# Prompt attention interleaved with the feature projections, with the K/V page buffers rearranged over the weight slots and loaded earlier

A Trainium2 kernel in raw Bass, reviewed for correctness before it was run.

## The reference

~~~python
import math
import jax
import jax.numpy as jnp
from jax import lax
import numpy as np
D_MODEL = 1024
BATCH = 1
SEQ = 512
DEPTH = 2
DEC_BATCH = 8
DEC_SEQ = 4
PAST_LEN = 2048
PAGE_SIZE = 128
HG_HEADS = 4
HG_DK = 128
HG_DV = 128
HG_CHUNK = 64
DA_HEADS = 4
DA_DK = 64
DA_DV = 2 * DA_DK
Q_BLOCK = 128
ROPE_THETA = 500000.0
ROT_DIM = DA_DK // 4
N_GROUPS = 4
EXPERTS_PER_GROUP = 4
N_EXPERTS = N_GROUPS * EXPERTS_PER_GROUP
TOP_K_IN_GROUP = 2
EXPERT_FF = D_MODEL // 2
NORM_EPS = 1e-6
NEG = -1e30
F_MIN = 1e-30
HG_OUT = HG_HEADS * HG_DV
DA_OUT = DA_HEADS * DA_DV
MIX_WIDTH = HG_OUT + DA_OUT
_W = [HG_HEADS * HG_DK, HG_HEADS * HG_DK, HG_HEADS * HG_DV, HG_HEADS * HG_DV,
      DA_HEADS * 2 * DA_DK, DA_HEADS * 2 * DA_DK, DA_HEADS * DA_DV]
IN_SPLITS = [int(v) for v in np.cumsum(_W)[:-1]]
IN_WIDTH = int(sum(_W))
kernel_name = "hymba_hgrn2_diffattn_hmoe_step"
def rms_norm(x, w):
    xf = x.astype(jnp.float32)
    y = xf * lax.rsqrt(jnp.mean(xf * xf, axis=-1, keepdims=True) + NORM_EPS)
    return (y * w.astype(jnp.float32)).astype(x.dtype)
def rope(x, pos):
    half = ROT_DIM // 2
    inv = ROPE_THETA ** (-jnp.arange(0, ROT_DIM, 2, dtype=jnp.float32) / ROT_DIM)
    ang = pos.astype(jnp.float32)[:, None] * inv[None, :]
    cos = jnp.cos(ang)[:, None, None, :]
    sin = jnp.sin(ang)[:, None, None, :]
    xr = x[..., :ROT_DIM].astype(jnp.float32)
    x1, x2 = xr[..., :half], xr[..., half:]
    rot = jnp.concatenate([x1 * cos - x2 * sin, x2 * cos + x1 * sin], axis=-1)
    return jnp.concatenate([rot.astype(x.dtype), x[..., ROT_DIM:]], axis=-1)
def project(xn, w_in, lb, pos):
    b, t, _ = xn.shape
    z = xn @ w_in
    hq, hf, hi, hg, dq, dk, dv = jnp.split(z, IN_SPLITS, axis=-1)
    f32 = jnp.float32
    q_h = hq.reshape(b, t, HG_HEADS, HG_DK).astype(f32) * HG_DK ** -0.5
    f_raw = hf.reshape(b, t, HG_HEADS, HG_DK).astype(f32)
    f = lb + (1.0 - lb) * jax.nn.sigmoid(f_raw)
    log_f = jnp.log(jnp.maximum(f, F_MIN))
    k_h = (1.0 - lb) * jax.nn.sigmoid(-f_raw)
    i_h = hi.reshape(b, t, HG_HEADS, HG_DV).astype(f32)
    q_d = rope(dq.reshape(b, t, DA_HEADS, 2, DA_DK), pos)
    k_d = rope(dk.reshape(b, t, DA_HEADS, 2, DA_DK), pos)
    v_d = dv.reshape(b, t, DA_HEADS, DA_DV)
    return q_h, k_h, i_h, log_f, hg, q_d, k_d, v_d
def hgrn2_recurrence(q, k, v, log_f, s0):
    b, t = q.shape[:2]
    c = HG_CHUNK if t % HG_CHUNK == 0 else t
    n = t // c
    def to_chunks(a):
        return a.reshape((b, n, c) + a.shape[2:]).swapaxes(0, 1)
    tri = jnp.tril(jnp.ones((c, c), dtype=bool))[None, :, :, None, None]
    def step(s, inp):
        qc, kc, vc, gc = inp
        g = jnp.cumsum(gc, axis=1)
        o_inter = jnp.einsum('bthk,bhkv->bthv', qc * jnp.exp(g), s)
        diff = g[:, :, None] - g[:, None, :]
        decay = jnp.where(tri, jnp.exp(jnp.minimum(diff, 0.0)), 0.0)
        a = jnp.einsum('bthk,btshk,bshk->bths', qc, decay, kc)
        o_intra = jnp.einsum('bths,bshv->bthv', a, vc)
        g_last = g[:, -1]
        s_new = jnp.exp(g_last)[..., None] * s + jnp.einsum(
            'bshk,bshv->bhkv', kc * jnp.exp(g_last[:, None] - g), vc)
        return s_new, o_inter + o_intra
    xs = (to_chunks(q), to_chunks(k), to_chunks(v), to_chunks(log_f))
    s_fin, o = lax.scan(step, s0, xs)
    return o.swapaxes(0, 1).reshape(b, t, HG_HEADS, HG_DV), s_fin
def diff_attn_core(q, qpos, segs, lam):
    scale = DA_DK ** -0.5
    scores = []
    for k, v, kpos in segs:
        s = jnp.einsum('bqhcd,bkhcd->bhcqk', q, k).astype(jnp.float32) * scale
        scores.append(jnp.where(kpos[None, :] <= qpos[:, None], s, NEG))
    p = jax.nn.softmax(jnp.concatenate(scores, axis=-1), axis=-1)
    a = p[:, :, 0] - lam * p[:, :, 1]
    outs = []
    off = 0
    for k, v, kpos in segs:
        nk = k.shape[1]
        outs.append(jnp.einsum('bhqk,bkhd->bqhd', a[..., off:off + nk], v.astype(jnp.float32)))
        off += nk
    return sum(outs)
def diff_attn_prompt(q, k, v, pos, lam):
    b, s = q.shape[:2]
    nb = s // Q_BLOCK
    qb = q.reshape(b, nb, Q_BLOCK, DA_HEADS, 2, DA_DK).swapaxes(0, 1)
    starts = jnp.arange(nb, dtype=jnp.int32) * Q_BLOCK
    def blk(args):
        qblk, start = args
        qpos = start + jnp.arange(Q_BLOCK, dtype=jnp.int32)
        return diff_attn_core(qblk, qpos, [(k, v, pos)], lam)
    out = lax.map(blk, (qb, starts))
    return out.swapaxes(0, 1).reshape(b, s, DA_HEADS, DA_DV)
def hier_moe(xn, w_r1, b_r1, w_r2, b_r2, w_gate, w_up, w_down):
    b, t, d = xn.shape
    xt = xn.reshape(-1, d)
    n = xt.shape[0]
    lg1 = (xt @ w_r1 + b_r1).astype(jnp.float32)
    p1 = jax.nn.softmax(lg1, axis=-1)
    grp = jnp.argmax(lg1, axis=-1)
    p_grp = jnp.take_along_axis(p1, grp[:, None], axis=-1)[:, 0]
    lg2 = (xt @ w_r2 + b_r2).astype(jnp.float32).reshape(n, N_GROUPS, EXPERTS_PER_GROUP)
    lg2g = jnp.take_along_axis(lg2, grp[:, None, None], axis=1)[:, 0]
    top_v, top_i = lax.top_k(lg2g, TOP_K_IN_GROUP)
    w2 = jax.nn.softmax(top_v, axis=-1)
    within = jnp.einsum('nk,nke->ne', w2, jax.nn.one_hot(top_i, EXPERTS_PER_GROUP, dtype=jnp.float32))
    gates = (p_grp[:, None, None] * jax.nn.one_hot(grp, N_GROUPS, dtype=jnp.float32)[:, :, None]
             * within[:, None, :]).reshape(n, N_EXPERTS).astype(xt.dtype)
    y = jnp.zeros_like(xt)
    for e in range(N_EXPERTS):
        h = jax.nn.silu(xt @ w_gate[e]) * (xt @ w_up[e])
        y = y + (h * gates[:, e:e + 1]) @ w_down[e]
    return y.reshape(b, t, d)
def trunk_layer(h, pos, s0, past, lam, lam_init, lb, attn_norm_w, w_in, hgrn_norm_w,
                diff_norm_w, w_o, ffn_norm_w, w_r1, b_r1, w_r2, b_r2, w_gate, w_up, w_down):
    b, t, _ = h.shape
    xn = rms_norm(h, attn_norm_w)
    q_h, k_h, i_h, log_f, g_h, q_d, k_d, v_d = project(xn, w_in, lb, pos)
    o_h, s_fin = hgrn2_recurrence(q_h, k_h, i_h, log_f, s0)
    if past is None:
        o_d = diff_attn_prompt(q_d, k_d, v_d, pos, lam)
    else:
        k_past, v_past, kpos_past = past
        o_d = diff_attn_core(q_d, pos, [(k_past, v_past, kpos_past), (k_d, v_d, pos)], lam)
    g = jax.nn.sigmoid(g_h.astype(jnp.float32)).reshape(b, t, HG_HEADS, HG_DV)
    oh = rms_norm(o_h, hgrn_norm_w) * g
    od = rms_norm(o_d, diff_norm_w) * (1.0 - lam_init)
    o = jnp.concatenate([oh.reshape(b, t, HG_OUT), od.reshape(b, t, DA_OUT)], axis=-1).astype(h.dtype)
    h = h + o @ w_o
    h = h + hier_moe(rms_norm(h, ffn_norm_w), w_r1, b_r1, w_r2, b_r2, w_gate, w_up, w_down)
    k_rows = k_d.reshape(b, t, DA_HEADS, 2 * DA_DK)
    return h, k_rows, v_d, s_fin
def setup_inputs(seed: int = 0) -> dict:
    key = jax.random.key(seed)
    ks = jax.random.split(key, 24)
    f32 = jnp.float32
    n_pages = PAST_LEN // PAGE_SIZE
    n_used = DEC_BATCH * n_pages
    n_pool = n_used + n_used // 4
    def nrm(k, shape, s):
        return jax.random.normal(k, shape, f32) * s
    page_table = jax.random.permutation(ks[5], n_pool)[:n_used].reshape(DEC_BATCH, n_pages).astype(jnp.int32)
    return {
        "x_prompt": nrm(ks[0], (BATCH, SEQ, D_MODEL), 1.0),
        "x_sample": nrm(ks[1], (DEC_BATCH, DEC_SEQ, D_MODEL), 1.0),
        "cache_k": nrm(ks[2], (DEPTH, n_pool, PAGE_SIZE, DA_HEADS, 2 * DA_DK), 1.0),
        "cache_v": nrm(ks[3], (DEPTH, n_pool, PAGE_SIZE, DA_HEADS, DA_DV), 1.0),
        "state_hgrn": nrm(ks[4], (DEPTH, DEC_BATCH, HG_HEADS, HG_DK, HG_DV), 0.5),
        "page_table": page_table,
        "attn_norm_w": 1.0 + nrm(ks[6], (DEPTH, D_MODEL), 0.02),
        "w_in": nrm(ks[7], (DEPTH, D_MODEL, IN_WIDTH), D_MODEL ** -0.5),
        "hgrn_lb": nrm(ks[8], (DEPTH, HG_HEADS * HG_DK), 0.5),
        "hgrn_norm_w": 1.0 + nrm(ks[9], (DEPTH, HG_DV), 0.02),
        "diff_lambda": nrm(ks[10], (DEPTH, 4, DA_DK), 0.1),
        "diff_norm_w": 1.0 + nrm(ks[11], (DEPTH, DA_DV), 0.02),
        "w_o": nrm(ks[12], (DEPTH, MIX_WIDTH, D_MODEL), MIX_WIDTH ** -0.5),
        "ffn_norm_w": 1.0 + nrm(ks[13], (DEPTH, D_MODEL), 0.02),
        "w_r1": nrm(ks[14], (DEPTH, D_MODEL, N_GROUPS), D_MODEL ** -0.5),
        "b_r1": nrm(ks[15], (DEPTH, N_GROUPS), 0.01),
        "w_r2": nrm(ks[16], (DEPTH, D_MODEL, N_EXPERTS), D_MODEL ** -0.5),
        "b_r2": nrm(ks[17], (DEPTH, N_EXPERTS), 0.01),
        "w_gate": nrm(ks[18], (DEPTH, N_EXPERTS, D_MODEL, EXPERT_FF), D_MODEL ** -0.5),
        "w_up": nrm(ks[19], (DEPTH, N_EXPERTS, D_MODEL, EXPERT_FF), D_MODEL ** -0.5),
        "w_down": nrm(ks[20], (DEPTH, N_EXPERTS, EXPERT_FF, D_MODEL), EXPERT_FF ** -0.5),
        "final_norm_w": 1.0 + nrm(ks[21], (D_MODEL,), 0.02),
    }
def reference(x_prompt, x_sample, cache_k, cache_v, state_hgrn, page_table, attn_norm_w, w_in,
              hgrn_lb, hgrn_norm_w, diff_lambda, diff_norm_w, w_o, ffn_norm_w, w_r1, b_r1,
              w_r2, b_r2, w_gate, w_up, w_down, final_norm_w):
    b, s = x_prompt.shape[:2]
    bd, t = x_sample.shape[:2]
    n_pages = page_table.shape[1]
    past_len = n_pages * PAGE_SIZE
    pos_p = jnp.arange(s, dtype=jnp.int32)
    pos_s = past_len + jnp.arange(t, dtype=jnp.int32)
    pos_past = jnp.arange(past_len, dtype=jnp.int32)
    p_lb = jax.nn.softmax(hgrn_lb.astype(jnp.float32), axis=0)
    lb_all = jnp.cumsum(p_lb, axis=0) - p_lb[0:1]
    hp, hs = x_prompt, x_sample
    kp_l, vp_l, sp_l, ks_l, vs_l, ss_l = [], [], [], [], [], []
    for l in range(DEPTH):
        lam_init = 0.8 - 0.6 * math.exp(-0.3 * l)
        dl = diff_lambda[l].astype(jnp.float32)
        lam = jnp.exp(jnp.sum(dl[0] * dl[1])) - jnp.exp(jnp.sum(dl[2] * dl[3])) + lam_init
        lb = lb_all[l].reshape(HG_HEADS, HG_DK)
        wl = (attn_norm_w[l], w_in[l], hgrn_norm_w[l], diff_norm_w[l], w_o[l], ffn_norm_w[l],
              w_r1[l], b_r1[l], w_r2[l], b_r2[l], w_gate[l], w_up[l], w_down[l])
        s0_p = jnp.zeros((b, HG_HEADS, HG_DK, HG_DV), jnp.float32)
        hp, k_rows, v_rows, s_fin = trunk_layer(hp, pos_p, s0_p, None, lam, lam_init, lb, *wl)
        kp_l.append(k_rows)
        vp_l.append(v_rows)
        sp_l.append(s_fin)
        k_past = cache_k[l][page_table].reshape(bd, past_len, DA_HEADS, 2, DA_DK)
        v_past = cache_v[l][page_table].reshape(bd, past_len, DA_HEADS, DA_DV)
        s0_s = state_hgrn[l].astype(jnp.float32)
        hs, k_rows, v_rows, s_fin = trunk_layer(hs, pos_s, s0_s, (k_past, v_past, pos_past),
                                                lam, lam_init, lb, *wl)
        ks_l.append(k_rows)
        vs_l.append(v_rows)
        ss_l.append(s_fin)
    y_prompt = rms_norm(hp, final_norm_w)
    y_sample = rms_norm(hs, final_norm_w)
    return (y_prompt, y_sample, jnp.stack(kp_l), jnp.stack(vp_l), jnp.stack(sp_l),
            jnp.stack(ks_l), jnp.stack(vs_l), jnp.stack(ss_l))
_drawn_inputs = setup_inputs
def setup_inputs(seed=0):
    import zlib
    import numpy as np
    out = dict(_drawn_inputs(seed))
    spreads = {}
    factors = {'hgrn_norm_w': 2.831, 'b_r1': 3.037, 'b_r2': 7.903, 'final_norm_w': 2.739}
    for name, (base, spread) in spreads.items():
        noise = np.random.default_rng([zlib.crc32(name.encode()), seed]).standard_normal(out[name].shape)
        drawn = base * np.exp(spread * noise) if base else spread * noise
        out[name] = jnp.asarray(drawn.astype(out[name].dtype))
    for name, factor in factors.items():
        out[name] = (out[name] * factor).astype(out[name].dtype)
    return out
~~~

## The kernel before

This version passed the check below.

Parts that the change does not touch are left out, as marked.

~~~python
import math
from contextlib import ExitStack
import concourse.bass as bass
from concourse import mybir
import numpy as np
ALU = mybir.AluOpType
ACT = mybir.ActivationFunctionType
F32 = mybir.dt.float32
U32 = mybir.dt.uint32
I32 = mybir.dt.int32
AX = mybir.AxisListType.X
L, D, S, DB, DT = 2, 1024, 512, 8, 4
H, DK, HD = 4, 64, 128
PAST, PAGE = 2048, 128
NPG = PAST // PAGE
P = 128
NS = DB * DT
TOK = S + NS
PT = S // P
NT = PT + 1
DC = D // P
WB = 512
NE, NG, EG, FF = 16, 4, 4, 512
C = 16
NB = S // C
EPS = 1e-6
NEG = -1e30
F_MIN = 1e-30
YROWS = NE * P
THETA = 500000.0
ROT = DK // 4
HALF = TOK // 2
MAXX = 2 * TOK // P
XV = {"sel": 7, "ids": 10, "x": 12, "h": 13, "back": 18, "low": 23, "all": 28}
XP = {"ids": 1, "x": 2, "gate_up": 3, "h": 4, "y": 5, "low": 6, "all": 7}
XA = {"silu": 1, "h": 2, "y": 4}
def rows(i):
    return P if i < PT else NS
def tok(i):
    return slice(i * P, i * P + rows(i))
def constants():
    p = np.arange(P)[:, None]
    f = np.arange(P)[None, :]
    pos = np.zeros((P, NT), np.float32)
    for i in range(PT):
        pos[:, i] = np.arange(P) + i * P
# ... lines 47 to 55 left out
    blocks = {
        "ident": (p == f), "cmask": np.where(f <= p, 0.0, NEG), "ones": np.ones((P, P)),
        "tri": (p < f), "iota": np.broadcast_to(f, (P, P)),
        "cos": np.concatenate([cos, cos], -1).reshape(P, -1),
# ... lines 60 to 77 left out
        items.append(("prep", h, 0))
        items += [("band", h, d) for d in range(C)]
        items.append(("keys", h, 0))
        items += [("round", h, r) for r in range(NB // 4)]
        items += [("close", h, 0), ("merge", h, 0)]
    items += [("s_keys", 0, 0), ("s_turn", 0, 0)] + [("s_batch", 0, b) for b in range(DB)]
    items += [("norm", 0, n) for n in range(H + 1)]
    return items
def weight_plan():
    plan = []
    for l in range(L):
        plan += [("in", l, j, (2, 3, 0, 1)[j % 4]) for j in range(7)]
        plan += [("out", l, n, n) for n in range(2)]
        for e in range(NE):
            for k in range(3):
                plan.append((("gate", "up", "down")[k], l, e, (2, 3, 4, 5, 0, 1)[(3 * e + k) % 6]))
    where, count = {}, [0] * 6
    for what, l, j, slot in plan:
        count[slot] += 1
        where[(what, l, j)] = (slot, count[slot])
    return plan, where
SPLITS = (4, 5, 6, 1, 2, 0, 3)
def build(nc, t_in, t_out):
    cst_np, at = constants()
    items = hgrn_items()
    plan, where = weight_plan()
    ctx = ExitStack()
    with ctx:
        def sb(name, n, dt=F32):
            return ctx.enter_context(nc.sbuf_tensor(name, [P, n], dt))
        def sem(name):
            return ctx.enter_context(nc.semaphore(name))
        bank = [ctx.enter_context(nc.psum_tensor(f"bank{i}", [P, 512], F32)) for i in range(8)]
        hid_a = sb("hid", NT * D)
        xT_a = sb("xT", DC * TOK)
        w_a = sb("wslots", 4 * 4096)
        h_a = sb("hgrn", 5 * H * TOK)
        t_a = sb("heads", 2 * H * S + NT * WB)
# ... lines 116 to 119 left out
        oT = xT
        def con(name, r=P):
            o, n = at[name]
            return cst[0:r, o:o + n]
        ident, ones, iota = con("ident"), con("ones"), con("iota")
        cosT = con("cos").rearrange("p (i n) -> p i n", i=NT)
        sinT = con("sin").rearrange("p (i n) -> p i n", i=NT)
        smask = con("smask").rearrange("p (b n) -> p b n", b=DB)
        def wslot(s):
            return w_a[:, 4096 * s:4096 * (s + 1)] if s < 4 else h_a[:, 4096 * (s - 4):4096 * (s - 3)]
        def weights(key, chunks):
            return wslot(where[key][0]).rearrange("p (c n) -> p c n", c=chunks)
        kpage = [w_a[:, 512 * s:512 * (s + 1)].rearrange("p (h n) -> p h n", h=H) for s in range(8)]
        vquad = [w_a[:, 4096 + 2048 * v:6144 + 2048 * v].rearrange("p (j h n) -> p j h n", j=4, h=H) for v in range(5)]
        NK, NV = len(kpage), len(vquad)
        hv = h_a[:, :].rearrange("p (k h n) -> p k h n", k=5, h=H)
        f_h, k_h, q_h, i_h, g_h = (hv[:, k] for k in range(5))
        def blk(a, h):
            return a[:, h, 0:S].rearrange("p (b c) -> p b c", c=C)
        qT = t_a[:, 0:2048].rearrange("p (h n) -> p h n", h=H)
        kT = t_a[:, 2048:4096].rearrange("p (h n) -> p h n", h=H)
        vtok = t_a[:, 4096:4096 + NT * WB].rearrange("p (i n) -> p i n", i=NT)
        xn = [m_a[:, 1024 * i:1024 * (i + 1)] for i in range(2)]
        junk = m_a[:, 2048:3072]
        qkt = [m_a[:, 3072 + 512 * i:3584 + 512 * i] for i in range(3)]
        e_p = [[m_a[:, 1024 * i + 512 * c:1024 * i + 512 * (c + 1)] for c in range(2)] for i in range(2)]
        aT = [m_a[:, 2048 + 512 * i:2560 + 512 * i] for i in range(2)]
        od = m_a[:, 3072:5120].rearrange("p (i n) -> p i n", i=PT)
        odsq = m_a[:, 5120:5248]
        NR = 9
        ev = [m_a[:, 512 * i:512 * (i + 1)] for i in range(2)]
        pv_ = [m_a[:, 1024 + 512 * i:1536 + 512 * i] for i in range(2)]
        FQ = 2048
# ... lines 153 to 158 left out
        f15 = m_a[:, 6272:6304]
        ktb = [a.rearrange("p (j h n) -> p j h n", j=4, h=H) for a in (w_a[:, 14336:16384], t_a[:, 0:2048])]
        scr = [t_a[:, 2048 + 512 * i:2560 + 512 * i] for i in range(6)]
        ptq = [t_a[:, 5120 + 512 * i:5632 + 512 * i].rearrange("p (j n) -> p j n", j=4) for i in range(2)]
# ... lines 163 to 255 left out
        xn_d = nc.dram_tensor("xn_scratch", [TOK, D], F32, kind="Internal").ap()
        y_d = nc.dram_tensor("y_scratch", [YROWS + 1, D], F32, kind="Internal").ap()
# ... lines 258 to 300 left out
        NPAR = 12
        NQ = DB * NPG // 4
        SLOTS = DB * NPG + 11
# ... lines 304 to 308 left out
        def vn(g):
            return 5 * (g // 4) + g % 4
        def last_use(key):
            what, l, j = key
            if what == "in":
# ... lines 314 to 332 left out
        def _(sp):
            with nc.allow_non_contiguous_dma(reason="small parameter columns"):
# ... lines 335 to 342 left out
                def load_w(n):
                    what, l, j, slot = plan[n]
                    cnt = where[(what, l, j)][1]
                    if cnt > 1:
                        before = next(k for k, v in where.items() if v == (slot, cnt - 1))
                        sp.wait_ge(*last_use(before))
                    if what == "in":
                        src = t_in["w_in"][l, :, SPLITS[j] * WB:(SPLITS[j] + 1) * WB]
# ... lines 351 to 367 left out
                sp.dma_start(brt[:, :, 0:NG], t_in["b_r1"].rearrange("(o l) n -> o l n", o=1).to_broadcast([P, L, NG])).then_inc(par, 16)
                sp.dma_start(brt[:, :, NG:], t_in["b_r2"].rearrange("(o l) n -> o l n", o=1).to_broadcast([P, L, NE])).then_inc(par, 16)
                sp.dma_start(ptab[0:1, :], t_in["page_table"].rearrange("(o b) j -> o (b j)", o=1)).then_inc(par, 16)
                for n in range(1, 4):
                    load_w(n)
                sp.wait_ge(par, 16 * NPAR)
                per = len(plan) // L
                for l in range(L):
                    for j in range(4 if l == 0 else 0, 7):
                        if l and j == 1:
                            sp.wait_ge(yg_in[NT - 1], 32 * l)
                        load_w(l * per + j)
                    sp.wait_ge(*last_use(("in", l, 6)))
                    def load_page(p, dst, cache, done):
                        page = sp.value_load(ptab[0:1, p:p + 1], min_val=0, max_val=t_in["cache_k"].shape[1] - 1)
                        sp.dma_start(dst.rearrange("p h n -> p (h n)"),
                                     cache[l, bass.ds(page, 1)].rearrange("o p h n -> (o p) (h n)")).then_inc(done, 16)
                    for g in range(NQ + 1):
                        for p in range(4 * g, min(4 * g + 4, DB * NPG)):
                            if p >= NK:
                                sp.wait_ge(kt_ps, l * DB * NPG + p - NK + 1)
                            load_page(p, kpage[p % NK], t_in["cache_k"], kl[p % NK])
                        if g:
                            v = l * NQ + g - 1
                            if g - 1 >= NV:
                                sp.wait_ge(pv_ps, vn(v - NV) + 1)
                            for j in range(4):
                                load_page(4 * (g - 1) + j, vquad[v % NV][:, j], t_in["cache_v"], vl[v % NV])
                    sp.wait_ge(kt_ps, (l + 1) * DB * NPG)
                    load_w(l * per + 7)
                    sp.wait_ge(pv_ps, (l + 1) * 5 * DB)
                    load_w(l * per + 8)
                    for q in range(3 * NE):
                        if q == 2:
                            sp.wait_ge(o_ok, 6 * (l + 1))
                        load_w(l * per + 9 + q)
                    def extra(t):
# ... lines 405 to 410 left out
                        sp.wait_ge(xp[l], t * XP["all"] + XP["y"])
                    sp.wait_ge(*last_use(("down", l, NE - 2)))
                    extra_tiles(sp, l + 1, extra)
                sp.wait_ge(moe_add, 10 * L)
                sp.dma_start(xT_a[:, 0:D], t_in["final_norm_w"].rearrange("(o n) -> o n", o=1).to_broadcast([P, D])).then_inc(fw_in, 16)
        @block.tensor
        def _(pe):
            mm, tr = nc.tensor.matmul, nc.tensor.transpose
            def norm_turn(m, i):
                pe.wait_ge(xn_ok, NT * m + i + 1)
                r = rows(i)
                for j in range(2):
# ... lines 423 to 425 left out
                    for c in range(4):
                        k = 4 * j + c
                        x = tr(bank[j][:, c * P:c * P + r], xn[i % 2][0:r, k * P:(k + 1) * P], ident[0:r, 0:r])
                    x.then_inc(xt_ps, 1)
            def proj_tok(l, n):
# ... lines 431 to 436 left out
                if g >= 2:
                    pe.wait_ge(tp_ok, g - 1)
                w = weights(("in", l, s), DC)
                for c in range(DC):
                    x = mm(bank[2 + n % 2][0:r, :], xT[:, c, tok(i)], w[:, c, :], start=(c == 0), stop=(c == DC - 1))
                x.then_inc(tp_ps, 1)
            def turn_qk(l, n):
# ... lines 444 to 447 left out
                if g >= 2:
                    pe.wait_ge(qk_ok, g - 1)
                for h in range(H):
                    x = tr(bank[4 + n % 2][:, h * P:h * P + r], qkt[n % 3][0:r, h * P:(h + 1) * P], ident[0:r, 0:r])
                x.then_inc(qk_ps, 1)
            def proj_feat(l, g):
# ... lines 454 to 457 left out
                if n >= 2:
                    pe.wait_ge(fp_ok, n - 1)
                w = weights(("in", l, s), DC)
                for c in range(DC):
                    x = mm(bank[6 + g % 2][:, 0:HALF], w[:, c, h * P:(h + 1) * P], xT[:, c, half * HALF:(half + 1) * HALF],
                           start=(c == 0), stop=(c == DC - 1))
                x.then_inc(fp_ps, 1)
            def scores(l, u):
# ... lines 466 to 468 left out
                for c in range(2):
                    o = bank[c + 2 * (u % 2)]
                    a, z = 64 * c, 64 * (c + 1)
                    q = qT[a:z, h, tok(i)]
                    if i > 0:
                        mm(o[:, 0:i * P], q, kT[a:z, h, 0:i * P], start=True, stop=True)
                    mm(o[:, i * P:(i + 1) * P], q, kT[a:z, h, tok(i)], start=True, stop=False)
                    x = mm(o[:, i * P:(i + 1) * P], ident, con("cmask"), start=False, stop=True)
                x.then_inc(pa_qk, 1)
            def turn_a(l, u):
                i, U = u // H, 16 * l + u
                pe.wait_ge(pa_comb, U + 1)
                if U >= 2:
                    pe.wait_ge(pa_ate, U - 1)
                for j in range(i + 1):
                    x = tr(bank[4 + u % 2][:, j * P:(j + 1) * P], e_p[u % 2][1][:, j * P:(j + 1) * P], ident)
                x.then_inc(pa_at, 1)
            def values(l, u):
                i, h, U = u // H, u % H, 16 * l + u
                pe.wait_ge(pa_ate, U + 1)
                if U >= 2:
                    pe.wait_ge(pa_od, U - 1)
                for j in range(i + 1):
                    x = mm(bank[6 + u % 2][:, 0:HD], aT[u % 2][:, j * P:(j + 1) * P], vtok[:, j, h * HD:(h + 1) * HD],
                           start=(j == 0), stop=(j == i))
                x.then_inc(pa_pv, 1)
            def page_turn(l, s):
                g = l * DB * NPG + s
                pe.wait_ge(kl[s % NK], 16 * (l * (DB * NPG // NK) + s // NK + 1))
                if g >= 2:
                    pe.wait_ge(kt_ok, g - 1)
                for h in range(H):
                    x = tr(bank[s % 2][:, h * P:(h + 1) * P], kpage[s % NK][:, h, :], ident)
                x.then_inc(kt_ps, 1)
            def quad_scores(l, g):
                G_ = l * NQ + g
                Q = qn(G_)
# ... lines 506 to 508 left out
                for h in range(H):
                    x = mm(bank[2][32 * h:32 * h + 32, :], qz[g // 4 % 2][:, h, :], ktb[g % 2][:, :, h, :], start=True, stop=True)
                x.then_inc(sq_ps, 1)
            def new_scores(l, b):
                B = l * DB + b
# ... lines 514 to 516 left out
                for h in range(H):
                    x = mm(bank[2][32 * h:32 * h + 32, 0:NS], qz[b % 2][:, h, :], kTs[:, h, :], start=True, stop=True)
                x.then_inc(sq_ps, 1)
            def turn_p(l, b, q):
                B = l * DB + b
# ... lines 522 to 526 left out
                if q < 4:
                    for j in range(4):
                        x = tr(bank[4][:, j * P:(j + 1) * P], scr[(4 * B + q) % 6][:, j * P:(j + 1) * P], ident)
                else:
                    x = tr(bank[4][0:NS, 0:P], scn[b % 2], ident)
                x.then_inc(pt_ps, 1)
            def quad_values(l, b, q):
                B = l * DB + b
# ... lines 535 to 538 left out
                if q < 4:
                    v = l * NQ + 4 * b + q
                    pe.wait_ge(vl[v % NV], 64 * (v // NV + 1))
                    for j in range(4):
                        for h in range(H):
                            x = mm(bank[5][32 * h:32 * h + 32, 0:HD], ptq[par][:, j, 32 * h:32 * h + 32], vquad[v % NV][:, j, h, :],
                                   start=(q == 0 and j == 0), stop=False)
                else:
                    for h in range(H):
                        x = mm(bank[5][32 * h:32 * h + 32, 0:HD], ptq[par][0:NS, 0, 32 * h:32 * h + 32],
                               vtok[0:NS, PT, h * HD:(h + 1) * HD], start=False, stop=True)
                x.then_inc(pv_ps, 1)
            def turn_o(l, b):
                B = l * DB + b
                pe.wait_ge(s_on, B + 1)
                pe.wait_ge(pt_ok, 5 * B + 5)
                tr(bank[4][:, 0:P], on, ident).then_inc(pt_ps, 1)
            def hgrn(l, item):
                kind, h, n = item
                hh = l * H + h
                if kind == "prep":
                    if hh >= 1:
                        pe.wait_ge(hclose, hh)
                    for i in range(PT):
                        x = tr(bank[6][:, i * P:(i + 1) * P], i_h[:, h, tok(i)], ident)
                    x.then_inc(hi_t, 1)
                elif kind == "band":
# ... lines 566 to 569 left out
                    if g >= 2:
                        pe.wait_ge(hacc, g - 1)
                    mm(bank[7 - n % 2][:, 0:NB * (C - n)], ones, pv_[n % 2][:, 0:NB * (C - n)], start=True, stop=True).then_inc(hbc, 1)
                elif kind == "keys":
                    pe.wait_ge(hacc, C * (hh + 1))
# ... lines 575 to 622 left out
            def sample_turn(l):
# ... lines 624 to 630 left out
                pe.wait_ge(sh_p, 2 + 2 * l)
                mm(bank[3][:, 0:H * DB * 10], ones, pv_[0][:, 0:H * DB * 10], start=True, stop=True).then_inc(sh_bcp, 1)
            def sample_batch(l, b):
                B = l * DB + b
# ... lines 635 to 645 left out
            def feature_sums(l, n):
# ... lines 647 to 650 left out
                w = S if n < 4 else H * NS
                mm(bank[6 + n % 2][:, 0:w], ones, pv_[n % 2][:, 0:w], start=True, stop=True).then_inc(nps, 1)
            def out_proj(l, n):
                i, s = n // 2, n % 2
# ... lines 655 to 660 left out
                for c in range(DC):
                    x = mm(bank[2 + n % 2][0:r, :], oT[:, c, tok(i)], w[:, c, :], start=(c == 0), stop=(c == DC - 1))
                x.then_inc(wo_ps, 1)
            def logits(l, i):
# ... lines 665 to 668 left out
                for c in range(DC):
                    x = mm(bank[4 + i % 2][0:rows(i), 0:NG + NE], xT[:, c, tok(i)], wr[:, l, c, :], start=(c == 0), stop=(c == DC - 1))
                x.then_inc(lg_ps, 1)
            def slot_ids(l, e):
                E_ = l * NE + e
# ... lines 674 to 676 left out
                for i in range(NT):
                    x = mm(bank[7][:, 0:2], sels[e % 2][:, i, :], tg[:, i, e, :], start=(i == 0), stop=(i == NT - 1))
                x.then_inc(id_ps, 1)
            def x_turn(l, e):
                E_ = l * NE + e
# ... lines 682 to 684 left out
                for j in range(2):
                    for c in range(4):
                        k = 4 * j + c
                        x = tr(bank[j][:, c * P:(c + 1) * P], xe[e % 2][:, k * P:(k + 1) * P], ident)
                    x.then_inc(xe_ps, 1)
            def gate_up(l, e):
                E_ = l * NE + e
# ... lines 692 to 694 left out
                for k, what in enumerate(("gate", "up")):
                    wwait(pe, (what, l, e))
                    w = weights((what, l, e), DC)
                    for c in range(DC):
                        x = mm(bank[2 + k][:, :], xeT[e % 2][:, c, :], w[:, c, :], start=(c == 0), stop=(c == DC - 1))
                    x.then_inc(gu_ps, 1)
            def h_turn(l, e):
                E_ = l * NE + e
# ... lines 703 to 705 left out
                for c in range(4):
                    x = tr(bank[4][:, c * P:(c + 1) * P], hgt[:, c * P:(c + 1) * P], ident)
                x.then_inc(ht_ps, 1)
            def down(l, e):
                E_ = l * NE + e
# ... lines 711 to 713 left out
                for n in range(2):
                    if E_ >= 1:
                        pe.wait_ge(y_ok, 2 * E_ - 1 + n)
                    for c in range(4):
                        x = mm(bank[5 + n][:, :], hT[e % 2][:, c, :], w[:, c, n * WB:(n + 1) * WB], start=(c == 0), stop=(c == 3))
                    x.then_inc(y_ps, 1)
            pe.wait_ge(first, 32)
            for l in range(L):
                if l:
                    pe.wait_ge(y_ok, 2 * NE * l)
                for i in range(NT):
                    norm_turn(2 * l, i)
                for n in range(15):
                    proj_tok(l, n)
                    if 1 <= n <= 10:
                        turn_qk(l, n - 1)
                for g in range(32):
                    proj_feat(l, g)
                pe.wait_ge(tp_ok, 15 * (l + 1))
                pe.wait_ge(fp_ok, 32 * (l + 1))
                pe.wait_ge(qk_ok, 10 * (l + 1))
                for v in range(16 + 3):
                    if v < 16:
                        scores(l, v)
                    if 2 <= v < 18:
                        turn_a(l, v - 2)
                    if 3 <= v:
                        values(l, v - 3)
                pe.wait_ge(pa_ate, 16 * (l + 1))
                for i in range(PT):
                    n = PT * l + i
                    pe.wait_ge(od_n, n + 1)
                    if n >= 2:
                        pe.wait_ge(od_ok, n - 1)
                    for h in range(H):
                        x = tr(bank[4 + i % 2][:, h * P:(h + 1) * P], od[:, i, h * P:(h + 1) * P], ident)
                    x.then_inc(od_t, 1)
                pe.wait_ge(od_ok, PT * (l + 1))
                pe.wait_ge(pa_od, 16 * (l + 1))
                pe.wait_ge(pa_exp, 16 * (l + 1))
                for s in range(SLOTS):
# ... lines 755 to 782 left out
                pe.wait_ge(msk_ok, l + 1)
                mm(bank[6][:, 0:NE], con("tri"), msk[:, 0, :], start=True, stop=True)
                for j in range(NT):
                    later = msk[:, j, :].unsqueeze(1).to_broadcast([P, NT - j, NE])
                    if j == NT - 1:
                        mm(bank[6][:, NE:NT * NE].rearrange("p (i e) -> p i e", e=NE), con("tri"), msk[:, 1:NT, :],
                           start=False, stop=False)
                    x = mm(bank[6][:, (j + 1) * NE:(NT + 1) * NE].rearrange("p (i e) -> p i e", e=NE), ones, later,
                           start=(j == 0), stop=(j == NT - 1))
                x.then_inc(pos_ps, 1)
# ... lines 793 to 808 left out
                def extra(t):
                    V_, A_ = t * XV["all"], t * XA["y"]
                    pe.wait_ge(xv[l], V_ + XV["sel"])
                    for i in range(NT):
                        x = mm(bank[7][:, 0:2], sel[:, i, :], tgx[:, i, :], start=(i == 0), stop=(i == NT - 1))
                    x.then_inc(xp[l], 1)
                    pe.wait_ge(xg[l], t * 16 + 16)
                    for k in range(DC):
                        x = tr(bank[k // 4][:, k % 4 * P:(k % 4 + 1) * P], xe[0][:, k * P:(k + 1) * P], ident)
                    x.then_inc(xp[l], 1)
                    pe.wait_ge(xv[l], V_ + XV["x"])
# ... lines 820 to 837 left out
                    for n in range(2):
                        if n:
                            pe.wait_ge(xv[l], V_ + XV["low"])
                        for i in range(NT):
                            x = mm(bank[i][0:rows(i), :], sel[:, i, 0:rows(i)], yt[0][:, n * WB:(n + 1) * WB], start=True, stop=True)
                        x.then_inc(xp[l], 1)
                    pe.wait_ge(xv[l], V_ + XV["all"])
# ... lines 845 to 847 left out
        def _(act):
            A = nc.scalar.activation
# ... lines 850 to 865 left out
            def feature_root(l, n):
# ... lines 867 to 869 left out
                if n >= 2:
                    act.wait_ge(o_ok, g - 1)
                A(ev[n % 2][:, 0:w], bank[6 + n % 2][:, 0:w], ACT.Sqrt, bias=con("eps"), scale=1.0 / HD).then_inc(nrt, 1)
            act.wait_ge(first, 32)
            for l in range(L):
# ... lines 875 to 879 left out
                for n in range(15):
# ... lines 881 to 892 left out
                    else:
                        dst = vtok[0:r, i, :]
                    A(dst, bank[2 + n % 2][0:r, :], ACT.Copy).then_inc(tp_ok, 1)
                for g in range(32):
                    s, h, half = g // 8, g // 2 % 4, g % 2
                    cols = slice(half * HALF, (half + 1) * HALF)
                    act.wait_ge(fp_ps, 32 * l + g + 1)
                    src = bank[6 + g % 2][:, 0:HALF]
                    if s == 0:
                        A(f_h[:, h, cols], src, ACT.Sigmoid)
                        x = A(k_h[:, h, cols], src, ACT.Sigmoid, scale=-1.0)
                    elif s == 1:
                        x = A(i_h[:, h, cols], src, ACT.Copy)
                    elif s == 2:
                        x = A(q_h[:, h, cols], src, ACT.Copy, scale=float(HD) ** -0.5)
                    else:
                        x = A(g_h[:, h, cols], src, ACT.Sigmoid)
                    x.then_inc(fp_ok, 1)
                for v in range(16 + 3):
                    if v < 16:
                        u, U = v, 16 * l + v
                        w = (u // H + 1) * P
                        act.wait_ge(pa_max, U + 1)
                        if v >= 2:
                            act.wait_ge(pa_at, U - 1)
                        for c in range(2):
                            x = A(e_p[u % 2][c][:, 0:w], bank[c + 2 * (u % 2)][:, 0:w], ACT.Exp,
                                  bias=mx[:, u % 2, c:c + 1], accum_out=ls[:, u % 2, c:c + 1])
                        x.then_inc(pa_exp, 1)
                    if 2 <= v < 18:
                        u, U = v - 2, 16 * l + v - 2
                        w = (u // H + 1) * P
                        act.wait_ge(pa_at, U + 1)
                        if v >= 4:
                            act.wait_ge(pa_pv, U - 1)
                        A(aT[u % 2][:, 0:w], bank[4 + u % 2][:, 0:w], ACT.Copy).then_inc(pa_ate, 1)
                act.wait_ge(od_sq, l + 1)
                A(rt16[:, :, :], ssq16[:, :, :], ACT.Sqrt, bias=con("eps"), scale=1.0 / HD).then_inc(od_rt, 1)
                act.wait_ge(od_t, PT * (l + 1))
                for s in range(SLOTS):
                    if s < len(items) and items[s][0] in ("round", "merge"):
                        kind, h, n = items[s]
                        hh = l * H + h
                        if kind == "merge" or n == 6:
                            half = int(kind == "merge")
                            act.wait_ge(hO, NB // 4 * hh + 4 * (half + 1))
                            A(ev[half], bank[7][:, :], ACT.Copy).then_inc(hO_sb, 1)
                    if s < DB * NPG:
                        G_ = l * NQ + s // 4
                        act.wait_ge(kt_ps, l * DB * NPG + s + 1)
                        if G_ >= 2:
                            act.wait_ge(sq_ps, qn(G_ - 2) + 1)
                        A(ktb[s // 4 % 2][:, s % 4].rearrange("p h n -> p (h n)"), bank[s % 2][:, :], ACT.Copy).then_inc(kt_ok, 1)
                    b, k = s // NPG - 1, s % NPG
                    if b >= 0 and 1 <= k < 4:
                        B = l * DB + b
# ... lines 949 to 952 left out
                    if b >= 0 and k in turns(b):
# ... lines 954 to 958 left out
                        if q < 4:
                            A(ptq[n % 2], bank[4][:, :].rearrange("p (j n) -> p j n", j=4), ACT.Copy).then_inc(pt_ok, 1)
                        else:
                            A(ptq[n % 2][0:NS, 0, :], bank[4][0:NS, 0:P], ACT.Copy).then_inc(pt_ok, 1)
                    if s < len(items) and items[s][0] == "norm":
                        feature_root(l, items[s][2])
# ... lines 965 to 971 left out
                for e in range(NE + 1):
                    if e < NE:
                        E_ = l * NE + e
# ... lines 975 to 978 left out
                    if e >= 1:
                        E_ = l * NE + e - 1
                        act.wait_ge(y_ps, 2 * E_ + 1)
                        if E_ >= 2:
                            act.wait_ge(y_st[(e - 1) % 2], 16 * (E_ // 2))
                        A(yt[(e - 1) % 2][:, 0:WB], bank[5][:, :], ACT.Copy).then_inc(y_ok, 1)
                        act.wait_ge(y_ps, 2 * E_ + 2)
                        A(yt[(e - 1) % 2][:, WB:D], bank[6][:, :], ACT.Copy).then_inc(y_ok, 1)
                    if e < NE:
                        E_ = l * NE + e
                        act.wait_ge(ht_ps, E_ + 1)
                        A(hT[e % 2].rearrange("p c n -> p (c n)"), bank[4][:, :], ACT.Copy).then_inc(ht_ok, 1)
                def extra(t):
                    P_, A_ = t * XP["all"], t * XA["y"]
                    act.wait_ge(xp[l], P_ + XP["gate_up"])
                    A(silu[0], bank[2][:, :], ACT.Silu).then_inc(xa[l], 1)
                    act.wait_ge(xp[l], P_ + XP["h"])
                    A(hT[0].rearrange("p c n -> p (c n)"), bank[4][:, :], ACT.Copy).then_inc(xa[l], 1)
                    act.wait_ge(xp[l], P_ + XP["y"])
                    for n in range(2):
                        A(yt[0][:, n * WB:(n + 1) * WB], bank[5 + n][:, :], ACT.Copy).then_inc(xa[l], 1)
                for b in range(2):
                    act.wait_ge(y_st[b], 16 * (NE // 2) * (l + 1))
# ... lines 1002 to 1004 left out
        def _(dve):
            V = nc.vector
# ... lines 1007 to 1063 left out
            def rope(l, n):
                i = n % NT
                r = rows(i)
                dve.wait_ge(tp_ok, 15 * l + n + 1)
                x = qkt[n % 3][0:r, :].rearrange("p (g n) -> p g n", n=DK)
                hr = ROT // 2
# ... lines 1070 to 1161 left out
            def scores_out(l, g):
                G_ = l * NQ + g
# ... lines 1164 to 1168 left out
            def new_out(l, b):
                B = l * DB + b
# ... lines 1171 to 1179 left out
            def o_rows(l, b):
                B = l * DB + b
# ... lines 1182 to 1186 left out
            def o_out(l, b):
                B = l * DB + b
# ... lines 1189 to 1232 left out
            def sample_batch(l, b):
                B = l * DB + b
# ... lines 1235 to 1359 left out
            def x_out(l, e):
                E_ = l * NE + e
# ... lines 1362 to 1365 left out
            def sel_build(l, e):
                E_ = l * NE + e
# ... lines 1368 to 1371 left out
            def ids_out(l, e):
                E_ = l * NE + e
# ... lines 1374 to 1376 left out
            for l in range(L):
                if l:
                    norm(2 * l)
                for n in range(15):
                    if n < 10:
                        rope(l, n)
                    if 1 <= n <= 10:
                        qk_out(l, n - 1)
                dve.wait_ge(fp_ok, 32 * l + 8)
                for h in range(H):
                    link(V.tensor_scalar(f_h[:, h, :], f_h[:, h, :], omlb[:, l, h:h + 1], lb[:, l, h:h + 1], ALU.mult, ALU.add))
# ... lines 1388 to 1390 left out
                for v in range(16 + 3):
# ... lines 1392 to 1399 left out
                    if 1 <= v < 17:
                        u, U = v - 1, 16 * l + v - 1
                        w = (u // H + 1) * P
                        e0, e1 = (e_p[u % 2][c][:, 0:w] for c in range(2))
                        dve.wait_ge(pa_exp, U + 1)
                        r_ = rl[:, u % 4, :]
                        link(V.reciprocal(r_, ls[:, u % 2, :]))
                        link(V.scalar_tensor_tensor(r_[:, 1:2], r_[:, 1:2], nlam[:, l:l + 1], ls[:, u % 2, 0:1], ALU.mult, ALU.mult))
                        link(V.scalar_tensor_tensor(e1, e1, r_[:, 1:2], e0, ALU.mult, ALU.add), pa_comb)
                    if 3 <= v:
                        u, U = v - 3, 16 * l + v - 3
                        i, h = u // H, u % H
                        dve.wait_ge(pa_pv, U + 1)
                        if v == 3:
                            for k in range(3):
                                dve.wait_ge(st_k[k], 16 * (l + 1) * sum(1 for x_ in range(5, 10) if x_ % 3 == k))
                        link(V.tensor_scalar(od[:, i, h * HD:(h + 1) * HD], bank[6 + u % 2][:, 0:HD], rl[:, u % 4, 0:1], None, ALU.mult), pa_od)
                        dve.wait_ge(pa_od, U + 1)
                        o = od[:, i, h * HD:(h + 1) * HD]
                        x = V.tensor_tensor_reduce(odsq, o, o, 1.0, 0.0, ALU.mult, ALU.add, ssq16[:, i, h:h + 1])
                link(x, od_sq)
                dve.wait_ge(od_rt, l + 1)
                link(V.reciprocal(rt16[:, :, :], rt16[:, :, :]))
                for i in range(PT):
                    o = od[:, i, :].rearrange("p (h n) -> p h n", h=H)
                    link(V.tensor_tensor(o, o, rt16[:, i, :].unsqueeze(2).to_broadcast([P, H, HD]), ALU.mult), od_n)
                for i in range(PT):
                    dve.wait_ge(od_t, PT * l + i + 1)
                    link(V.tensor_scalar(oT[:, H:2 * H, tok(i)], bank[4 + i % 2][:, :].rearrange("p (h n) -> p h n", h=H),
# ... lines 1429 to 1470 left out
                for e in range(NE):
                    if e + 2 < NE:
                        sel_build(l, e + 2)
                    E_ = l * NE + e
# ... lines 1475 to 1483 left out
                def extra(t):
                    P_, A_, V_ = t * XP["all"], t * XA["y"], t * XV["all"]
# ... lines 1486 to 1534 left out
        def _(pool):
            G = nc.gpsimd
# ... lines 1537 to 1571 left out
            def y_store(l, e):
                E_ = l * NE + e
# ... lines 1574 to 1577 left out
            for l in range(L):
# ... lines 1579 to 1584 left out
                for i in range(NT):
                    r = rows(i)
                    pool.wait_ge(tp_ok, 15 * l + 10 + i + 1)
                    dst = (t_out["v_prompt"][l, 0, tok(i)] if i < PT else t_out["v_sample"][l].rearrange("b t h n -> (b t) h n"))
                    G.dma_start(dst.rearrange("t h n -> t (h n)"), vtok[0:r, i, :]).then_inc(st_v, 16)
                if l:
                    pool.wait_ge(od_ok, PT * (l + 1))
# ... lines 1592 to 1594 left out
                for b in range(DB):
                    B = l * DB + b
# ... lines 1597 to 1614 left out
                for e in range(NE):
                    E_ = l * NE + e
# ... lines 1617 to 1652 left out
_INS = ["x_prompt", "x_sample", "cache_k", "cache_v", "state_hgrn", "page_table", "attn_norm_w", "w_in", "hgrn_lb",
        "hgrn_norm_w", "diff_lambda", "diff_norm_w", "w_o", "ffn_norm_w", "w_r1", "b_r1", "w_r2", "b_r2",
        "w_gate", "w_up", "w_down", "final_norm_w"]
_OUTS = {"y_prompt": (1, S, D), "y_sample": (DB, DT, D), "k_prompt": (L, 1, S, H, HD), "v_prompt": (L, 1, S, H, HD),
         "s_prompt": (L, 1, H, HD, HD), "k_sample": (L, DB, DT, H, HD), "v_sample": (L, DB, DT, H, HD),
         "s_sample": (L, DB, H, HD, HD)}
def kernel(**inputs):
# ... lines 1660 to 1663 left out
    for name in _INS:
        a = np.ascontiguousarray(inputs[name])
        arrays[f"in_{name}"] = a
        t_in[name] = nc.dram_tensor(f"in_{name}", a.shape, mybir.dt.from_np(a.dtype), kind="ExternalInput").ap()
    c = constants()[0]
    arrays["in_constants"] = c
    t_in["constants"] = nc.dram_tensor("in_constants", c.shape, F32, kind="ExternalInput").ap()
    for name, shape in _OUTS.items():
        t_out[name] = nc.dram_tensor(f"out_{name}", shape, F32, kind="ExternalOutput").ap()
# ... lines 1673 to 1676 left out
~~~

## The change

The prompt attention used to start only after all 32 feature projections. It now runs in the same loop, eight groups behind (`AT0 = 8`), so that the tensor, scalar and vector engines overlap the two jobs. To leave banks 6 and 7 to the projections, attention gives up double buffering of its transpose and value outputs and uses banks 4 and 5 alone. The K pages move to slot 1 and the V quads to slots 2, 3 and 0, in the order in which the input weights are finished, so page loads can start as each weight is done. The two output weights swap slots to follow the pages.

~~~diff
--- before.py
+++ after.py
@@ -30,8 +30,9 @@
 THETA = 500000.0
 ROT = DK // 4
 HALF = TOK // 2
 MAXX = 2 * TOK // P
+AT0 = 8
 XV = {"sel": 7, "ids": 10, "x": 12, "h": 13, "back": 18, "low": 23, "all": 28}
 XP = {"ids": 1, "x": 2, "gate_up": 3, "h": 4, "y": 5, "low": 6, "all": 7}
 XA = {"silu": 1, "h": 2, "y": 4}
 def rows(i):
@@ -86,9 +87,9 @@
 def weight_plan():
     plan = []
     for l in range(L):
         plan += [("in", l, j, (2, 3, 0, 1)[j % 4]) for j in range(7)]
-        plan += [("out", l, n, n) for n in range(2)]
+        plan += [("out", l, n, 1 - n) for n in range(2)]
         for e in range(NE):
             for k in range(3):
                 plan.append((("gate", "up", "down")[k], l, e, (2, 3, 4, 5, 0, 1)[(3 * e + k) % 6]))
     where, count = {}, [0] * 6
@@ -128,10 +129,10 @@
         def wslot(s):
             return w_a[:, 4096 * s:4096 * (s + 1)] if s < 4 else h_a[:, 4096 * (s - 4):4096 * (s - 3)]
         def weights(key, chunks):
             return wslot(where[key][0]).rearrange("p (c n) -> p c n", c=chunks)
-        kpage = [w_a[:, 512 * s:512 * (s + 1)].rearrange("p (h n) -> p h n", h=H) for s in range(8)]
-        vquad = [w_a[:, 4096 + 2048 * v:6144 + 2048 * v].rearrange("p (j h n) -> p j h n", j=4, h=H) for v in range(5)]
+        kpage = [w_a[:, 4096 + 512 * s:4096 + 512 * (s + 1)].rearrange("p (h n) -> p h n", h=H) for s in range(8)]
+        vquad = [w_a[:, o:o + 2048].rearrange("p (j h n) -> p j h n", j=4, h=H) for o in (8192, 10240, 12288, 0, 2048)]
         NK, NV = len(kpage), len(vquad)
         hv = h_a[:, :].rearrange("p (k h n) -> p k h n", k=5, h=H)
         f_h, k_h, q_h, i_h, g_h = (hv[:, k] for k in range(5))
         def blk(a, h):
@@ -376,21 +377,23 @@
                     for j in range(4 if l == 0 else 0, 7):
                         if l and j == 1:
                             sp.wait_ge(yg_in[NT - 1], 32 * l)
                         load_w(l * per + j)
-                    sp.wait_ge(*last_use(("in", l, 6)))
                     def load_page(p, dst, cache, done):
                         page = sp.value_load(ptab[0:1, p:p + 1], min_val=0, max_val=t_in["cache_k"].shape[1] - 1)
                         sp.dma_start(dst.rearrange("p h n -> p (h n)"),
                                      cache[l, bass.ds(page, 1)].rearrange("o p h n -> (o p) (h n)")).then_inc(done, 16)
+                    sp.wait_ge(*last_use(("in", l, 3)))
                     for g in range(NQ + 1):
                         for p in range(4 * g, min(4 * g + 4, DB * NPG)):
                             if p >= NK:
                                 sp.wait_ge(kt_ps, l * DB * NPG + p - NK + 1)
                             load_page(p, kpage[p % NK], t_in["cache_k"], kl[p % NK])
                         if g:
                             v = l * NQ + g - 1
-                            if g - 1 >= NV:
+                            if g <= NV:
+                                sp.wait_ge(*last_use(("in", l, (4, 4, 5, 6, 6)[g - 1])))
+                            else:
                                 sp.wait_ge(pv_ps, vn(v - NV) + 1)
                             for j in range(4):
                                 load_page(4 * (g - 1) + j, vquad[v % NV][:, j], t_in["cache_v"], vl[v % NV])
                     sp.wait_ge(kt_ps, (l + 1) * DB * NPG)
@@ -477,20 +480,20 @@
                 x.then_inc(pa_qk, 1)
             def turn_a(l, u):
                 i, U = u // H, 16 * l + u
                 pe.wait_ge(pa_comb, U + 1)
-                if U >= 2:
-                    pe.wait_ge(pa_ate, U - 1)
+                if U >= 1:
+                    pe.wait_ge(pa_ate, U)
                 for j in range(i + 1):
-                    x = tr(bank[4 + u % 2][:, j * P:(j + 1) * P], e_p[u % 2][1][:, j * P:(j + 1) * P], ident)
+                    x = tr(bank[4][:, j * P:(j + 1) * P], e_p[u % 2][1][:, j * P:(j + 1) * P], ident)
                 x.then_inc(pa_at, 1)
             def values(l, u):
                 i, h, U = u // H, u % H, 16 * l + u
                 pe.wait_ge(pa_ate, U + 1)
-                if U >= 2:
-                    pe.wait_ge(pa_od, U - 1)
+                if U >= 1:
+                    pe.wait_ge(pa_od, U)
                 for j in range(i + 1):
-                    x = mm(bank[6 + u % 2][:, 0:HD], aT[u % 2][:, j * P:(j + 1) * P], vtok[:, j, h * HD:(h + 1) * HD],
+                    x = mm(bank[5][:, 0:HD], aT[u % 2][:, j * P:(j + 1) * P], vtok[:, j, h * HD:(h + 1) * HD],
                            start=(j == 0), stop=(j == i))
                 x.then_inc(pa_pv, 1)
             def page_turn(l, s):
                 g = l * DB * NPG + s
@@ -728,18 +731,19 @@
                     if 1 <= n <= 10:
                         turn_qk(l, n - 1)
                 for g in range(32):
                     proj_feat(l, g)
-                pe.wait_ge(tp_ok, 15 * (l + 1))
-                pe.wait_ge(fp_ok, 32 * (l + 1))
-                pe.wait_ge(qk_ok, 10 * (l + 1))
-                for v in range(16 + 3):
-                    if v < 16:
+                    v = g - AT0
+                    if v == 0:
+                        pe.wait_ge(tp_ok, 15 * (l + 1))
+                        pe.wait_ge(qk_ok, 10 * (l + 1))
+                    if 0 <= v < 16:
                         scores(l, v)
                     if 2 <= v < 18:
                         turn_a(l, v - 2)
-                    if 3 <= v:
+                    if 3 <= v < 19:
                         values(l, v - 3)
+                pe.wait_ge(fp_ok, 32 * (l + 1))
                 pe.wait_ge(pa_ate, 16 * (l + 1))
                 for i in range(PT):
                     n = PT * l + i
                     pe.wait_ge(od_n, n + 1)
@@ -907,10 +911,10 @@
                         x = A(q_h[:, h, cols], src, ACT.Copy, scale=float(HD) ** -0.5)
                     else:
                         x = A(g_h[:, h, cols], src, ACT.Sigmoid)
                     x.then_inc(fp_ok, 1)
-                for v in range(16 + 3):
-                    if v < 16:
+                    v = g - AT0
+                    if 0 <= v < 16:
                         u, U = v, 16 * l + v
                         w = (u // H + 1) * P
                         act.wait_ge(pa_max, U + 1)
                         if v >= 2:
@@ -924,9 +928,9 @@
                         w = (u // H + 1) * P
                         act.wait_ge(pa_at, U + 1)
                         if v >= 4:
                             act.wait_ge(pa_pv, U - 1)
-                        A(aT[u % 2][:, 0:w], bank[4 + u % 2][:, 0:w], ACT.Copy).then_inc(pa_ate, 1)
+                        A(aT[u % 2][:, 0:w], bank[4][:, 0:w], ACT.Copy).then_inc(pa_ate, 1)
                 act.wait_ge(od_sq, l + 1)
                 A(rt16[:, :, :], ssq16[:, :, :], ACT.Sqrt, bias=con("eps"), scale=1.0 / HD).then_inc(od_rt, 1)
                 act.wait_ge(od_t, PT * (l + 1))
                 for s in range(SLOTS):
@@ -1412,9 +1416,9 @@
                         dve.wait_ge(pa_pv, U + 1)
                         if v == 3:
                             for k in range(3):
                                 dve.wait_ge(st_k[k], 16 * (l + 1) * sum(1 for x_ in range(5, 10) if x_ % 3 == k))
-                        link(V.tensor_scalar(od[:, i, h * HD:(h + 1) * HD], bank[6 + u % 2][:, 0:HD], rl[:, u % 4, 0:1], None, ALU.mult), pa_od)
+                        link(V.tensor_scalar(od[:, i, h * HD:(h + 1) * HD], bank[5][:, 0:HD], rl[:, u % 4, 0:1], None, ALU.mult), pa_od)
                         dve.wait_ge(pa_od, U + 1)
                         o = od[:, i, h * HD:(h + 1) * HD]
                         x = V.tensor_tensor_reduce(odsq, o, o, 1.0, 0.0, ALU.mult, ALU.add, ssq16[:, i, h:h + 1])
                 link(x, od_sq)
~~~

## The check

The check is the build for the chip, then a run in the instruction-level simulator with its race detector on. The run must end, and the outputs must be finite and agree with the reference within bounds. The ways it can end:

A. it passes
B. a data race: two accesses to the same memory (SBUF, PSUM or DRAM) that nothing orders, a PSUM bank conflict among them
C. a semaphore race: a wait that different increments can meet, or an increment or clear that is not ordered with a wait and can change what the wait sees
D. deadlock or hang: instructions wait on each other for ever, whether the build finds the cycle, the simulator stops, or the run times out
E. NaN or inf turns up in an output or on the way
F. wrong values: finite, but they differ from the reference by more than the check allows
G. a read of memory that was never written or still holds another tile's data, or an access out of bounds
H. the build refuses the kernel: no space, an operand or instruction that the hardware rules do not allow, or a check of the builder such as low-precision accumulation
I. the chip stops the program with an error

## The review, before the run

**V quads over live input weights (least trust).** The `in` weights sit in slots `(2, 3, 0, 1)[j % 4]`. So `in 3` is in slot 1, `in 4` in slot 2, `in 5` in slot 3 and `in 6` in slot 0.

The new `vquad` offsets `(8192, 10240, 12288, 0, 2048)` place quads 0 and 1 on `in 4`, quad 2 on `in 5`, and quads 3 and 4 on `in 6`. The new guard is `last_use(("in", l, (4, 4, 5, 6, 6)[g - 1]))`. It is indexed by `g - 1`, while the destination is `vquad[v % NV]` with `v = l * NQ + g - 1`.

- Layer 0: `v = g - 1`, so guard and buffer agree.
- Layer 1: `NQ = 8 * 16 // 4 = 32` and `32 % 5 = 2`. The first five loads go to quads 2, 3, 4, 0, 1, but the guards are still 4, 4, 5, 6, 6.

At `l = 1, g = 1`, SP waits only for the end of `in 4`. That is 16 feature groups, `fp_ps` 48 if the omitted `last_use` counts groups as `proj_feat` does. It then writes four pages into `w_a[:, 12288:14336]`. Those columns are chunks 0 to 3 of `in 5`, which PE reads for groups 16 to 23, until `fp_ps` reaches 56.

Nothing orders these DMAs against those matmuls. SP has already issued K pages 0 to 7, which need no `kt_ps`. PE meanwhile has eight groups to run with attention steps between them, so the window is wide.

Quads 3 and 4 at `g = 2, 3` have the wrong guard too. They are saved because page 8 first waits for `kt_ps >= 128 + 1`, and PE reaches `page_turn` only after every projection. The old wait on `("in", l, 6)` covered every phase of the ring.

**K pages.** They lie in columns 4096 to 8191, which is slot 1. The wait on `("in", l, 3)` is the right one. Safe.

**Output weights.** `out 0` goes to slot 1 after all `kt_ps`, and `out 1` to slot 0 after all `pv_ps`. Both match the new page regions, and `where` carries the slot to the readers. Safe.

**PSUM banks.**
- Scores use banks 0 to 3. `tp_ok` 15(l+1) is waited for before `scores(0)`.
- Banks 4 and 5 were used by `turn_qk`. `qk_ok` 10(l+1) is waited for there too.
- Bank 4 is reused after `pa_ate >= U`, so the previous copy has finished.
- Bank 5 is reused after `pa_od >= U`, so the previous read has finished.
- Banks 6 and 7 belong to the projections until `fp_ok` 32(l+1), which precedes the HGRN work. Safe.

**Deadlock.**
- PE step v needs `pa_comb` of v-2, `pa_ate` of v-3 and `pa_od` of v-4. ACT and DVE produce these by their step v-1, from PE results of step v-1 or earlier.
- ACT `exp(v)` needs `pa_at` of v-2, which PE gives in step v without needing `exp(v)`.
- `proj_feat(g)` needs ACT's group g-2.
- DVE's visible `fp_ok` wait of 32l+8 is met before attention starts.
- The omitted DVE lines before the attention loop could add a later `fp_ok` wait, which would hang. That is unlikely, since f and k both come from groups 0 to 7.

**Trip counts.** g = 0 to 31 gives v up to 23, so all 16 scores, 16 transposes and 16 value steps are issued. The increments are unchanged.

**SBUF reuse.** `e_p`, `aT` and `od` overlay `xn`, `junk` and `qkt`, whose users are ended by `tp_ok`, `qk_ok` and `st_k`. `oT` is `xT`, and it is written only after `od_t`, which PE issues after `fp_ok` 32(l+1). `ktb[0]` in the second half of slot 3 is written only after `od_t`. Safe.

**Numerics.** The arithmetic is unchanged. The overwritten weights would spoil the layer 1 HGRN queries, but the race detector should stop the run on the unordered accesses first.

Chances: A 4, B 88, C 1, D 3, E 0.5, F 2, G 1, H 0.4, I 0.1.

Forecast: B

## The result

The version failed with a data race.

~~~text
RaceCondition: Single-core race (core 0)
WRITE(wslots) without proper synchronization with prior op READ(wslots) which is PE instruction #3669, but this WRITE is only synchronized with PE instructions through #3658. The current op is SDMA packets on HWDGE queue of SP (qSPDynamicHW) engines 0,1,2,3,4,5,6,7,8,9,10,11,12,13,14,15 (#347 on engine 0).
Prior Instruction I-13711 :  PE Matmult wait:S[feat_proj_ready]>=47 out=[dt.float32@bank6_set:[[512, 128], [1, 272]]] in=[dt.float32@xT_set:[[4352, 128], [1, 272]], dt.float32@wslots_set+12288:[[16384, 128], [1, 128]]] start_tensor_calc=True stop_tensor_calc=False tile_size=(128, 128) tile_position=(0, 0) 
Current Instruction I-4139 :  SP DMACopy out=[dt.float32@wslots_set+12288:[[16384, 128], [1, 512]], R64[SP_bcreg0_lo:SP_bcreg0_hi]] in=[dt.float32@in_cache_v_set:R[SP_tmp_4137][[512, 128], [1, 512]], R64[SP_bcreg0_lo:SP_bcreg0_hi]] queue=qSPDynamicHW mode=Copy oob_is_err=True cce_op=AluOpType.bypass single_packet=False ant_dge_precooked=True  update:S[v_quad_loaded2]+=16
~~~

## The repair

A later version passed the same check. Against the failing version:

~~~diff
--- before.py
+++ after.py
@@ -385,19 +385,19 @@
                     sp.wait_ge(*last_use(("in", l, 3)))
                     for g in range(NQ + 1):
                         for p in range(4 * g, min(4 * g + 4, DB * NPG)):
                             if p >= NK:
                                 sp.wait_ge(kt_ps, l * DB * NPG + p - NK + 1)
                             load_page(p, kpage[p % NK], t_in["cache_k"], kl[p % NK])
                         if g:
                             v = l * NQ + g - 1
                             if g <= NV:
-                                sp.wait_ge(*last_use(("in", l, (4, 4, 5, 6, 6)[g - 1])))
+                                sp.wait_ge(*last_use(("in", l, (4, 4, 5, 6, 6)[v % NV])))
                             else:
                                 sp.wait_ge(pv_ps, vn(v - NV) + 1)
                             for j in range(4):
                                 load_page(4 * (g - 1) + j, vquad[v % NV][:, j], t_in["cache_v"], vl[v % NV])
                     sp.wait_ge(kt_ps, (l + 1) * DB * NPG)
                     load_w(l * per + 7)
                     sp.wait_ge(pv_ps, (l + 1) * 5 * DB)
                     load_w(l * per + 8)
                     for q in range(3 * NE):
~~~

## Why

**Buffers and guards.** The `in` weights lie in slots `(2, 3, 0, 1)[j % 4]`, so `in 4` is in slot 2, `in 5` in slot 3 and `in 6` in slot 0. The change lays the V quads at offsets `(8192, 10240, 12288, 0, 2048)`. Quads 0 and 1 cover `in 4`, quad 2 covers the first half of `in 5`, and quads 3 and 4 cover `in 6`.

The single wait on `("in", l, 6)` before all page loads is gone. Each of the first five V loads of a layer now waits on `last_use(("in", l, (4, 4, 5, 6, 6)[g - 1]))`, but it writes `vquad[v % NV]` with `v = l * NQ + g - 1`. The guard is chosen by the load's place in the layer, the buffer by a count that runs on across layers. The two agree only if the ring starts each layer at quad 0.

**Arithmetic.** `NQ` is 8 * 16 // 4 = 32 and `NV` is 5. In layer 0, v = g - 1, so guard and buffer match. In layer 1, at g = 1, v = 32 and 32 % 5 = 2. SP waits for the last use of `in 4` and then writes quad 2, over chunks 0 to 3 of `in 5`.

**The message.**
- The write goes to `wslots_set+12288` and updates `v_quad_loaded2`, which fits the first page of quad 2.
- The read is a matmul on `bank6` with `wait:S[feat_proj_ready]>=47`. If that semaphore is `fp_ok`, the wait is n - 1, so n = 48: layer 1, g = 16, the first group on `in 5`. Weight columns 0 to 127 from 12288 and `start_tensor_calc=True` fit h = 0, c = 0.
- The write is ordered with PE only through #3658, and the read is #3669. After group 15, attention step 7 issues `scores(7)` with 6 matmuls, `turn_a(5)` with 2 transposes and `values(4)` with 2 matmuls. That is 10, and the next is the first matmul of group 16. So 3658 + 11 = 3669, if only tensor instructions are numbered, and #3658 is the last matmul of group 15, where the use of `in 4` ends.

**Why only this load is exposed.** At g = 2 and 3 in layer 1, the loads go to quads 3 and 4 under the guards of `in 4` and `in 5`, which are also too early. But page 8 first waits for `kt_ps` to reach 129. PE issues that page turn after all 32 groups, so every input weight is finished by then. At g = 1 only pages 4 to 7 come first, and they need no `kt_ps`.

**The repair.** One index changes: `(4, 4, 5, 6, 6)[g - 1]` becomes `(4, 4, 5, 6, 6)[v % NV]`. Guard and destination now come from the same number. In layer 1 the five guards are `in 5`, `in 6`, `in 6`, `in 4`, `in 4`, and each load waits for the weight it overwrites. The last two are met already. Layer 0 is unchanged, because v % 5 = g - 1 there. This is a real ordering, not a silenced check, and the repaired version passed.

The rest of the change stays as it was and so did not cause the failure: `AT0`, attention on banks 4 and 5 alone, the K pages in slot 1 and the swapped output weights.

**Not settled.** The body of `last_use` and the lines that name the semaphores are left out, so those two identifications rest on the matching numbers. The run stopped at the first page, so it does not show how many later groups would have read V data as weights.

## On a chip

It could do harm on a chip: V page data could replace chunks 0 to 3 of `in 5` while groups 16 to 23 of layer 1 still read them, giving finite but wrong HGRN queries in any group that reads after the write lands. The Trainium skill's page "Trainium Architecture — The Big Picture" calls unsynchronised concurrent access to the same memory a real hazard, and the code does not order this write after those reads; how many groups would be hit depends on timing that no run shows.

## The review in hindsight

The review was right in cause, place and letter. The deciding step was to compare the two indices on nearby lines: "It is indexed by `g - 1`, while the destination is `vquad[v % NV]`", followed by "`32 % 5 = 2`". Layer 0 alone would have looked correct; running the ring into layer 1 with numbers exposed the mismatch.

It also predicted the details the tool reported: the write at column 12288, the ordering only through the end of `in 4`, and an unordered read among groups 16 to 23 (the one named is in group 16). It saw that the wrong guards at g = 2 and 3 are covered by the `kt_ps` wait, which left one exposed load.

It marked where this argument depends on an omitted body, "if the omitted `last_use` counts groups as `proj_feat` does", and the 11-instruction gap in the message bears that out. No real flaw shows in the argument.

## What to carry to other kernels

When one wait for everything is split into a wait per buffer, check that guard and buffer are chosen by the same index. If a ring counter runs on across an outer loop, work out the first trips of the second pass: with 32 loads per layer and 5 buffers, layer 1 starts at buffer 2, not 0. Also see which loads are covered only by some other wait that happens to come first, since the first load after the split may have none.
